# A change to a kernel

A Trainium2 kernel in Tile for eight cores. Each change is traced through the code before it is run; then its result is given, and at the end why.

## The inputs

From the reference program:

~~~python
D_MODEL = 1024
BATCH = 1
SEQ = 1024
DEPTH = 1
N_META = 16
ROPE_THETA = 500000.0
NORM_EPS = 1e-5
DA_HEADS = 8
DA_HEAD_DIM = 64
DA_V_DIM = 2 * DA_HEAD_DIM
DA_QK_WIDTH = DA_HEADS * 2 * DA_HEAD_DIM
DA_WIDTH = DA_HEADS * DA_V_DIM
DA_ROT_DIM = DA_HEAD_DIM // 4
Q_BLOCK = 128
GLA_HEADS = 4
GLA_KEY_DIM = D_MODEL // 2
GLA_VAL_DIM = D_MODEL
GLA_DK = GLA_KEY_DIM // GLA_HEADS
GLA_DV = GLA_VAL_DIM // GLA_HEADS
GLA_GATE_RANK = 16
GLA_GATE_NORMALIZER = 16.0
GLA_CHUNK = 64
IN_SPLITS = (DA_QK_WIDTH, DA_QK_WIDTH, DA_WIDTH, DA_WIDTH,
             GLA_KEY_DIM, GLA_KEY_DIM, GLA_VAL_DIM, GLA_VAL_DIM,
             GLA_GATE_RANK,
             D_MODEL, D_MODEL)
W_IN_COLS = 4 * 1024 + 512 + 512 + 1024 + 1024 + 16 + 2 * 1024
kernel_name = "hybrid_diffattn_gla_gated_block"
_drawn_inputs = setup_float32
def setup_float32(seed: int = 0) -> dict:
    key = jax.random.key(0)
    ks = jax.random.split(key, 17)
    f32 = jnp.float32
    n = lambda k, shape, s: jax.random.normal(k, shape, f32) * s
    return {
        "x": n(ks[0], (BATCH, SEQ, D_MODEL), 1.0),
        "meta_tokens": n(ks[1], (N_META, D_MODEL), 1.0),
        "norm_w": 1.0 + n(ks[2], (DEPTH, D_MODEL), 0.02),
        "w_in": n(ks[3], (DEPTH, D_MODEL, W_IN_COLS), D_MODEL ** -0.5),
        "lam_q1": n(ks[4], (DEPTH, DA_HEAD_DIM), 0.1),
        "lam_k1": n(ks[5], (DEPTH, DA_HEAD_DIM), 0.1),
        "lam_q2": n(ks[6], (DEPTH, DA_HEAD_DIM), 0.1),
        "lam_k2": n(ks[7], (DEPTH, DA_HEAD_DIM), 0.1),
        "da_subln_w": 1.0 + n(ks[8], (DEPTH, DA_V_DIM), 0.02),
        "gla_gate_w2": n(ks[9], (DEPTH, GLA_GATE_RANK, GLA_KEY_DIM), GLA_GATE_RANK ** -0.5),
        "gla_gate_b": n(ks[10], (DEPTH, GLA_KEY_DIM), 0.01),
        "gla_norm_w": 1.0 + n(ks[11], (DEPTH, GLA_DV), 0.02),
        "w_branch_a": n(ks[12], (DEPTH, DA_WIDTH, D_MODEL), DA_WIDTH ** -0.5),
        "w_branch_b": n(ks[13], (DEPTH, GLA_VAL_DIM, D_MODEL), GLA_VAL_DIM ** -0.5),
        "w_out": n(ks[14], (DEPTH, D_MODEL, D_MODEL), D_MODEL ** -0.5),
        "final_norm_w": 1.0 + n(ks[15], (D_MODEL,), 0.02),
    }
def setup_float32(seed=0):
    import zlib
    import numpy as np
    out = dict(_drawn_inputs(seed))
    spreads = {}
    factors = {'norm_w': 3.398,
     'lam_k1': 7.521,
     'lam_q2': 8.0,
     'lam_k2': 3.013,
     'da_subln_w': 34.987,
     'gla_gate_b': 27.094,
     'gla_norm_w': 28.973,
     'final_norm_w': 8.178}
    for name, (base, spread) in spreads.items():
        noise = np.random.default_rng([zlib.crc32(name.encode()), seed]).standard_normal(out[name].shape)
        drawn = base * np.exp(spread * noise) if base else spread * noise
        out[name] = __import__('jax').numpy.asarray(drawn.astype(out[name].dtype))
    for name, factor in factors.items():
        out[name] = (out[name] * factor).astype(out[name].dtype)
    return out
def setup_inputs():
    return {k: jnp.asarray(v).astype(jnp.bfloat16) for k, v in setup_float32(0).items()}
~~~

## The kernel

This version passes the check below. Parts that the changes do not touch are left out, as marked.

~~~python
import math
# ... lines 2 to 7 stand in the diff
    tile_mesh_alltoall_device,
)
AF = mybir.ActivationFunctionType
ALU = mybir.AluOpType
AX = mybir.AxisListType
F32 = mybir.dt.float32
BF16 = mybir.dt.bfloat16
GROUPS = [list(range(8))]
N_META = 16
LAM_INIT = 0.8 - 0.6 * math.exp(-0.3 * 0)
EPS = 1e-5
NEG = -1.0e30
def input_shard_spec():
    return {}
def _tables():
    i = np.arange(128)
    ident = np.eye(128)
    rot = np.zeros((128, 128))
    for base in (0, 64):
        for r in range(8):
            rot[base + 8 + r, base + r] = -1.0
            rot[base + r, base + 8 + r] = 1.0
    causal = np.where(i[None, :] <= i[:, None], 0.0, NEG)
    base16 = ((i[:, None] // 16 == i[None, :] // 16) & (i[:, None] <= i[None, :])).astype(float)
    consts = np.concatenate([ident, rot, causal, base16], axis=1)
    half = 8
# ... lines 34 to 42 left out
    trig = np.concatenate([cos, sin], axis=1)
# ... lines 44 to 50 left out
def kernel(tc, ins, outs):
    nc = tc.nc
    PE, V, S, G, SP = nc.tensor, nc.vector, nc.scalar, nc.gpsimd, nc.sync
# ... lines 54 to 61 left out
    pid = SP.partition_id()
    gh = pid // 2
    pe_pid = PE.partition_id()
    off = PE.snap((pe_pid % 2) * 512)
    from contextlib import ExitStack
    with ExitStack() as es:
        pool = es.enter_context(tc.sbuf_pool(name="sb", bufs=1))
        work = es.enter_context(tc.sbuf_pool(name="work", bufs=2))
        p_s = es.enter_context(tc.psum_pool(name="p_s", bufs=2))
        p_m = es.enter_context(tc.psum_pool(name="p_m", bufs=2))
        p_t = es.enter_context(tc.psum_pool(name="p_t", bufs=2))
        def mm_ps(shape, dtype=F32, name="mm"):
            return p_m.tile(shape, dtype, name=name, tag="mm")
        def at_ps(shape, dtype=F32, name="at"):
            return p_t.tile(shape, dtype, name=name, tag="at")
        consts = pool.tile([128, 512], BF16, name="consts")
        S.dma_start(out=consts[:], in_=c_d[:])
        ident, rot = consts[:, 0:128], consts[:, 128:256]
        causal, base16 = consts[:, 256:384], consts[:, 384:512]
        nw_b = pool.tile([128, 8], BF16, name="nw_b")
        S.dma_start(out=nw_b[:], in_=ins["norm_w"][0].rearrange("(k p) -> p k", p=128))
        xt = [pool.tile([128, 1024], BF16, name=f"xt{i}") for i in range(8)]
        for i in range(4):
            SP.dma_start(out=xt[i][:], in_=x[i * 128 : (i + 1) * 128, :])
        def load_cols(dst, col, width):
            SP.dma_start(out=dst, in_=w_in[:, bass.ds(col, width)].rearrange("(k p) c -> p k c", p=128))
        w_aq = pool.tile([128, 8, 128], BF16, name="w_aq")
        w_ak = pool.tile([128, 8, 128], BF16, name="w_ak")
        w_vz = pool.tile([128, 8, 256], BF16, name="w_vz")
        xm = pool.tile([128, 1024], BF16, name="xm")
        G.memset(xm[:], 0.0)
# ... lines 93 to 98 left out
        load_cols(w_ak[:], 1024 + pid * 128, 128)
        SP.dma_start(out=xm[112:128, :], in_=ins["meta_tokens"][:, :])
        for base in (0, 64):
            SP.dma_start(out=trig[base : base + 16, :], in_=t_d[base : base + 16, :])
        load_cols(w_aq[:], pid * 128, 128)
        for i in range(4, 8):
            SP.dma_start(out=xt[i][:], in_=x[i * 128 : (i + 1) * 128, :])
        w_lr = pool.tile([128, 8, 128], BF16, name="w_lr")
        G.memset(w_lr[:], 0.0)
        G.dma_start(out=w_lr[:, :, 0:16], in_=w_in[:, 7168:7184].rearrange("(k p) c -> p k c", p=128))
        w2b = pool.tile([128, 128], BF16, name="w2b")
        G.memset(w2b[:], 0.0)
        SP.dma_start(out=w2b[0:16, :], in_=ins["gla_gate_w2"][0][:, bass.ds(gh * 128, 128)])
        gb_b = pool.tile([128, 1], BF16, name="gb_b")
        SP.dma_start(out=gb_b[:], in_=ins["gla_gate_b"][0][bass.ds(gh * 128, 128)].unsqueeze(1))
        load_cols(w_vz[:, :, 0:128], 2048 + pid * 128, 128)
        load_cols(w_vz[:, :, 128:256], 3072 + pid * 128, 128)
        metamask = pool.tile([128, 1], F32, name="metamask")
        G.dma_start(out=metamask[:], in_=mm_d[:])
        lamv = pool.tile([128, 4, 64], BF16, name="lamv")
        for n, nm in enumerate(("lam_q1", "lam_q2", "lam_k1", "lam_k2")):
            G.dma_start(out=lamv[:, n, :], in_=ins[nm][0].partition_broadcast(128))
        sw_b = pool.tile([128, 3], BF16, name="sw_b")
        G.dma_start(out=sw_b[:, 0:1], in_=ins["da_subln_w"][0].unsqueeze(1))
        G.dma_start(out=sw_b[:, 1:3], in_=ins["gla_norm_w"][0].rearrange("(k p) -> p k", p=128))
# ... lines 124 to 131 left out
        SP.dma_start(out=sel[:], in_=sel_d[bass.ds(pid, 1)].rearrange("o p c -> (o p) c"))
        xo = pool.tile([128, 1024], BF16, name="xo")
        for i in range(8):
            SP.dma_start(out=xo[i * 16 : (i + 1) * 16, :], in_=x[bass.ds(pid * 16 + i * 128, 16), :])
        w_a = pool.tile([128, 8, 1024], BF16, name="w_a")
        w_b = pool.tile([128, 8, 1024], BF16, name="w_b")
        w_gt = pool.tile([128, 8, 256], BF16, name="w_gt")
        load_cols(w_gt[:, :, 0:128], 7184 + pid * 128, 128)
        load_cols(w_gt[:, :, 128:256], 8208 + pid * 128, 128)
        SP.dma_start(out=w_b[:], in_=ins["w_branch_b"][0].rearrange("(k p) c -> p k c", p=128))
        SP.dma_start(out=w_a[:], in_=ins["w_branch_a"][0].rearrange("(k p) c -> p k c", p=128))
        w_o = pool.tile([128, 8, 1024], BF16, name="w_o")
        SP.dma_start(out=w_o[:], in_=ins["w_out"][0].rearrange("(k p) c -> p k c", p=128))
        fw = pool.tile([128, 1024], BF16, name="fw")
        SP.dma_start(out=fw[:], in_=ins["final_norm_w"][:].partition_broadcast(128))
        S.preload_act_table_set("natural_log_exp_and_others")
        nhalf = pool.tile([128, 8], F32, name="nhalf")
        G.memset(nhalf[:], -0.5)
# ... lines 150 to 152 left out
        V.tensor_copy(identf[:], ident)
        wps = p_s.tile([128, 1024], F32, name="s_ps", tag="s_ps")
        for _ in range(10):
            PE.matmul(wps[:, 0:512], lhsT=warm[:, 0:128], rhs=warm[:], start=True, stop=True)
        def rsqrt_mean(ss, inv_n, name):
            a = work.tile([128, 1], F32, name="rs_a", bufs=4)
            r = work.tile([128, 1], F32, name="rs_r", bufs=4)
            G.tensor_scalar(out=a[:], in0=ss, scalar1=inv_n, scalar2=EPS, op0=ALU.mult, op1=ALU.add)
            G.tensor_tensor(r[:], a[:], nhalf[:, 0:1], ALU.pow)
            return r
        uT = pool.tile([128, 8, 1040], BF16, name="uT")
        ssx = pool.tile([128, 9], F32, name="ssx")
        rst = pool.tile([128, 9], F32, name="rst")
        Rb = pool.tile([128, 1040], F32, name="Rb")
        def sumsq(src, dst, on_act):
            if on_act:
                junk = work.tile([128, 1024], BF16, name="junk", bufs=1)
                S.activation(out=junk[:], in_=src, func=AF.Square, accum_out=dst)
            else:
                junk2 = work.tile([128, 1024], BF16, name="junk2", bufs=1)
                V.scalar_tensor_tensor(out=junk2[:], in0=src, scalar=1.0, in1=src, op0=ALU.mult, op1=ALU.mult, accum_out=dst)
        def row_scale(c0, c1):
            a = work.tile([128, 4], F32, name="rsx_a")
            G.tensor_scalar(out=a[:, 0 : c1 - c0], in0=ssx[:, c0:c1], scalar1=1.0 / 1024, scalar2=EPS, op0=ALU.mult, op1=ALU.add)
            G.tensor_tensor(rst[:, c0:c1], a[:, 0 : c1 - c0], nhalf[:, 0 : c1 - c0], ALU.pow)
            rp = mm_ps([128, 512])
            for c in range(c0, c1):
                PE.transpose(rp[:, (c - c0) * 128 : (c - c0 + 1) * 128], rst[:, c : c + 1].to_broadcast([128, 128]), identf[:])
            if c0 < 8:
                S.copy(out=Rb[:, c0 * 128 : c1 * 128], in_=rp[:])
            else:
                S.copy(out=Rb[:, 1024:1040], in_=rp[:, 112:128])
        flip = [0]
        def evac_scale(dst, src, scale):
            flip[0] ^= 1
            if flip[0]:
                V.tensor_scalar(out=dst, in0=src, scalar1=scale, scalar2=None, op0=ALU.mult)
            else:
                S.activation(out=dst, in_=src, func=AF.Copy, scale=scale)
        def evac_copy(dst, src):
            flip[0] ^= 1
            if flip[0]:
                V.tensor_copy(dst, src)
            else:
                S.copy(out=dst, in_=src)
        def make_uT(hf):
            for k in range(8):
                if k % 4 == 0:
                    ps4 = p_s.tile([128, 4, 512], BF16, name="uT_ps", tag="s_ps")
                for i in range(4):
                    PE.transpose(ps4[:, k % 4, i * 128 : (i + 1) * 128], xt[4 * hf + i][:, k * 128 : (k + 1) * 128], ident)
                evac_scale(uT[:, k, hf * 512 : (hf + 1) * 512], ps4[:, k % 4, :], nw[:, k : k + 1])
# ... lines 205 to 208 left out
        kT = pool.tile([128, 1040], BF16, name="kT")
        qz = [pool.tile([128, 1024], BF16, name=f"qz{m}") for m in range(2)]
        G.memset(qz[0][:], 0.0)
        G.memset(qz[1][:], 0.0)
        def proj_rope(w, c0, n, scale, is_q):
            ps = mm_ps([128, 512])
            for k in range(8):
                PE.matmul(ps[:, 0:n], lhsT=w[:, k, :], rhs=uT[:, k, c0 : c0 + n], start=(k == 0), stop=(k == 7))
            raw = work.tile([128, 512], BF16, name="raw")
            V.scalar_tensor_tensor(out=raw[:, 0:n], in0=ps[:, 0:n], scalar=scale, in1=Rb[:, c0 : c0 + n], op0=ALU.mult, op1=ALU.mult)
            ps2 = mm_ps([128, 512])
            PE.matmul(ps2[:, 0:n], lhsT=rot, rhs=raw[:, 0:n], start=True, stop=True)
            a = work.tile([128, 512], BF16, name="rope_a")
            G.tensor_tensor(a[:, 0:n], raw[:, 0:n], cos[:, c0 : c0 + n], ALU.mult)
            b = work.tile([128, 512], BF16, name="rope_b")
            V.tensor_tensor(b[:, 0:n], ps2[:, 0:n], sin[:, c0 : c0 + n], ALU.mult)
            if is_q:
                for m in range(2):
                    r = slice(64 * m, 64 * m + 64)
                    V.tensor_tensor(qz[m][r, c0 : c0 + n], a[r, 0:n], b[r, 0:n], ALU.add)
            else:
                V.tensor_tensor(kT[:, c0 : c0 + n], a[:, 0:n], b[:, 0:n], ALU.add)
        make_uT(0)
        ps = mm_ps([128, 8, 128], BF16)
        for k in range(8):
            PE.transpose(ps[:, k, :], xm[:, k * 128 : (k + 1) * 128], ident)
        V.tensor_tensor(uT[:, :, 1024:1040], ps[:, :, 112:128], nw[:].unsqueeze(2).to_broadcast([128, 8, 16]), ALU.mult)
        sumsq(xm[:], ssx[:, 8:9], True)
        row_scale(8, 9)
        proj_rope(w_ak, 0, 512, 1.0, False)
        proj_rope(w_aq, 0, 512, 0.125, True)
# ... lines 240 to 259 stand in the diff
        V.tensor_copy(Rg[:, 0:16], Rb[:, 1024:1040])
        V.tensor_copy(Rg[:, 16:528], Rb[:, bass.ds(voff, 512)])
        rg = pool.tile([128, 4], F32, name="rg")
        V.tensor_copy(rg[:], rst[:, bass.ds(vcol, 4)])
        rgh = pool.tile([128, 4], F32, name="rgh")
        V.tensor_scalar(out=rgh[:], in0=rg[:], scalar1=0.5, scalar2=None, op0=ALU.mult)
        lrT = pool.tile([128, 528], BF16, name="lrT")
        ps = p_s.tile([128, 1024], F32, name="s_ps", tag="s_ps")
        for k in range(8):
            PE.matmul(ps[:, 496:512], lhsT=w_lr[:, k, :], rhs=uT[:, k, 1024:1040], start=(k == 0), stop=(k == 7))
        for k in range(8):
            PE.matmul(ps[:, 512:1024], lhsT=w_lr[:, k, :], rhs=uT[:, k, bass.ds(off, 512)], start=(k == 0), stop=(k == 7))
        V.tensor_tensor(lrT[:], ps[:, 496:1024], Rg[:], ALU.mult)
# ... lines 273 to 278 stand in the diff
        ln_inst = S.activation(out=t_abs[:], in_=t_abs[:], func=AF.Ln, bias=1.0)
        lg = pool.tile([128, 528], F32, name="lg")
        V.tensor_scalar(out=lg[:], in0=gk_ps[:, 496:1024], scalar1=gb[:], scalar2=0.0, op0=ALU.add, op1=ALU.min)
        G.tensor_tensor(lg[:], lg[:], t_abs[:], ALU.subtract)
        ones = pool.tile([128, 528], BF16, name="ones")
# ... lines 284 to 312 stand in the diff
        zg = pool.tile([128, 4, 256], BF16, name="zg")
        ps = p_s.tile([128, 1024], F32, name="s_ps", tag="s_ps")
        for k in range(8):
            PE.matmul(ps[:, 496:512], lhsT=w_gk[:, k, :], rhs=uT[:, k, 1024:1040], start=(k == 0), stop=(k == 7))
        for k in range(8):
            PE.matmul(ps[:, 512:1024], lhsT=w_gk[:, k, :], rhs=uT[:, k, bass.ds(off, 512)], start=(k == 0), stop=(k == 7))
        V.tensor_tensor(gk[:], ps[:, 496:1024], Rg[:], ALU.mult)
        for n in range(5):
            ps = mm_ps([128, 512])
            for k in range(8):
                lhsT = uT[:, k, 912:1040] if n == 0 else uT[:, k, bass.ds(off + 128 * (n - 1), 128)]
                PE.matmul(ps[:, 0:256], lhsT=lhsT, rhs=w_g[:, k, 0:256], start=(k == 0), stop=(k == 7))
            evac_scale(vg[:, n, :], ps[:, 0:256], rmeta[:] if n == 0 else rg[:, n - 1 : n])
        ps = mm_ps([128, 512])
        for k in range(8):
            PE.matmul(ps[:], lhsT=w_gq[:, k, :], rhs=uT[:, k, bass.ds(off, 512)], start=(k == 0), stop=(k == 7))
        V.scalar_tensor_tensor(out=gq[:], in0=ps[:], scalar=128.0 ** -0.5, in1=Rg[:, 16:528], op0=ALU.mult, op1=ALU.mult)
        bm = bc[:, 0:16]
        br = bc[:, 16:528].rearrange("p (n t) -> p n t", t=128)
        bprev = bc[:, 15:527].rearrange("p (n t) -> p n t", t=128)[:, :, 0:1]
        blast = br[:, :, 127:128]
        gq3 = gq[:].rearrange("p (n t) -> p n t", t=128)
        gk3 = gk[:, 16:528].rearrange("p (n t) -> p n t", t=128)
        dif = pool.tile([128, 4, 128], F32, name="dif", tag="xt0")
        G.tensor_tensor(dif[:], br, bprev.to_broadcast([128, 4, 128]), ALU.subtract)
        eq = pool.tile([128, 4, 128], BF16, name="eq", tag="lg")
        S.activation(out=eq[:], in_=dif[:], func=AF.Exp, scale=1.0 / 16)
# ... lines 340 to 342 left out
        G.tensor_tensor(dif2[:], blast.to_broadcast([128, 4, 128]), br, ALU.subtract)
        ek = pool.tile([128, 4, 128], BF16, name="ek", tag="t_abs")
        S.activation(out=ek[:], in_=dif2[:], func=AF.Exp, scale=1.0 / 16)
        Ks = pool.tile([128, 5, 128], BF16, name="Ks")
        G.memset(Ks[:, 4, :], 0.0)
        V.tensor_tensor(Ks[:, 0:4, :], ek[:], gk3, ALU.mult)
        difm = pool.tile([128, 16], F32, name="difm")
        G.tensor_tensor(difm[:], bc[:, 15:16].to_broadcast([128, 16]), bm, ALU.subtract)
        ekm = pool.tile([128, 16], BF16, name="ekm")
        S.activation(out=ekm[:], in_=difm[:], func=AF.Exp, scale=1.0 / 16)
# ... lines 353 to 355 left out
        G.tensor_tensor(dd[:].unsqueeze(2), blast, bprev, ALU.subtract)
        S.activation(out=dcy[:], in_=dd[:], func=AF.Exp, scale=1.0 / 16)
        dst = pool.tile([128, 5], F32, name="dst")
        ds_ = pool.tile([128, 5], F32, name="ds_")
        G.tensor_tensor(ds_[:, 0:4].unsqueeze(2), bprev, bc[:, 15:16].unsqueeze(1).to_broadcast([128, 4, 1]), ALU.subtract)
        G.tensor_tensor(ds_[:, 4:5], bc[:, 527:528], bc[:, 15:16], ALU.subtract)
        S.activation(out=dst[:], in_=ds_[:], func=AF.Exp, scale=1.0 / 16)
        ps = mm_ps([128, 5, 128], BF16)
        for n in range(5):
            PE.transpose(ps[:, n, :], Ks[:, n, :], ident)
        K2 = pool.tile([128, 5, 128], BF16, name="K2")
        evac_copy(K2[:], ps[:])
        Sm = pool.tile([128, 256], F32, name="Sm")
        ps = mm_ps([128, 256])
        PE.matmul(ps[:], lhsT=K2[:, 4, :], rhs=vg[:, 0, :], start=True, stop=True)
        V.tensor_copy(Sm[:], ps[:])
        Sl = [None]
        for n in range(4):
            ps = mm_ps([128, 256])
            PE.matmul(ps[:], lhsT=K2[:, n, :], rhs=vg[:, n + 1, :], start=True, stop=True)
            sn = pool.tile([128, 256], F32, name=f"Sl{n + 1}")
            if n == 0:
                V.tensor_copy(sn[:], ps[:])
            else:
                V.scalar_tensor_tensor(out=sn[:], in0=Sl[n][:], scalar=dcy[:, n : n + 1], in1=ps[:], op0=ALU.mult, op1=ALU.add)
            Sl.append(sn)
        sfin = pool.tile([128, 256], BF16, name="sfin")
# ... lines 383 to 457 stand in the diff
        G.tensor_tensor(d16[:], b16, b16[:, :, 7:8].to_broadcast([128, 32, 16]), ALU.subtract)
        V.tensor_scalar(out=d16[:], in0=d16[:], scalar1=640.0, scalar2=-640.0, op0=ALU.min, op1=ALU.max)
        X0 = pool.tile([128, 512], BF16, name="X0", tag="ones")
        X1 = pool.tile([128, 512], BF16, name="X1", tag="lrT")
        d16f = d16[:].rearrange("p m t -> p (m t)")
        S.activation(out=X0[:], in_=d16f, func=AF.Exp, scale=1.0 / 16)
        S.activation(out=X1[:], in_=d16f, func=AF.Exp, scale=-1.0 / 16)
        V.tensor_tensor(X0[:], X0[:], gq[:], ALU.mult)
        V.tensor_tensor(X1[:], X1[:], gk[:, 16:528], ALU.mult)
        ps = mm_ps([128, 4, 128])
        for n in range(4):
            c = slice(n * 128, (n + 1) * 128)
            PE.matmul(ps[:, n, :], lhsT=X1[:, c], rhs=X0[:, c], start=True, stop=True)
        V.tensor_tensor(A[:], ps[:], base16.unsqueeze(1).to_broadcast([128, 4, 128]), ALU.mult)
        for h in (16, 32, 64):
            nb = 512 // (2 * h)
            bh = bc[:, 16:528].rearrange("p (m t) -> p m t", t=2 * h)
            ref = bh[:, :, h - 1 : h].to_broadcast([128, nb, h])
            dh = pool.tile([128, nb, 2 * h], F32, name=f"dh{h}", tag={16: "xt3", 32: "xt4", 64: "xt5"}[h])
            G.tensor_tensor(dh[:, :, 0:h], ref, bh[:, :, 0:h], ALU.subtract)
            G.tensor_tensor(dh[:, :, h:], bh[:, :, h:], ref, ALU.subtract)
            Xh = pool.tile([128, nb, 2 * h], BF16, name=f"Xh{h}")
            S.activation(out=Xh[:], in_=dh[:], func=AF.Exp, scale=1.0 / 16)
            gqh = gq[:].rearrange("p (m t) -> p m t", t=2 * h)
            gkh = gk[:, 16:528].rearrange("p (m t) -> p m t", t=2 * h)
            V.tensor_tensor(Xh[:, :, 0:h], Xh[:, :, 0:h], gkh[:, :, 0:h], ALU.mult)
            V.tensor_tensor(Xh[:, :, h:], Xh[:, :, h:], gqh[:, :, h:], ALU.mult)
            ps = mm_ps([128, 4, 64])
            per = nb // 4
            for n in range(4):
                blk = Xh[:, n * per : (n + 1) * per, :]
                PE.matmul(ps[:, n, :], lhsT=blk.rearrange("p m t -> p (m t)"), rhs=blk[:, :, h:], start=True, stop=True)
# ... lines 490 to 495 stand in the diff
                PE.matmul(ps[:, 0:256], lhsT=uT[:, k, bass.ds(off + 128 * n, 128)], rhs=w_g[:, k, 256:512], start=(k == 0), stop=(k == 7))
# ... lines 497 to 503 stand in the diff
            for hf in range(2):
                ps = mm_ps([128, 512], name="gate_ps")
                for k in range(8):
                    PE.matmul(ps[:], lhsT=w_gt[:, k, g * 128 : (g + 1) * 128], rhs=uT[:, k, hf * 512 : (hf + 1) * 512], start=(k == 0), stop=(k == 7))
                gs = work.tile([128, 512], F32, name="gs", tag="junk2", bufs=1)
                V.tensor_tensor(gs[:], ps[:], Rb[:, hf * 512 : (hf + 1) * 512], ALU.mult)
                tanh_insts.append(S.activation(
                    out=gtS[:, :, g, 4 * hf : 4 * hf + 4, :].rearrange("p r i j -> p i r j"),
                    in_=gs[:].rearrange("p (i r j) -> p i r j", i=4, r=8), func=AF.Tanh, scale=0.5))
        v_pid = V.partition_id()
        S0 = pool.tile([128, 256], F32, name="S0")
        V.tensor_scalar(out=S0[:], in0=srcv[:, bass.ds((v_pid // 2) * 2, 1), :].squeeze(1), scalar1=sel[:, 1:2], scalar2=None, op0=ALU.mult)
        V.scalar_tensor_tensor(out=S0[:], in0=Sm[:], scalar=sel[:, 0:1], in1=S0[:], op0=ALU.mult, op1=ALU.add)
        Sn = pool.tile([128, 4, 256], BF16, name="Sn", tag="w_ak")
        V.tensor_copy(Sn[:, 0, :], S0[:])
        for n in range(1, 4):
            V.scalar_tensor_tensor(out=Sn[:, n, :], in0=S0[:], scalar=dst[:, n : n + 1], in1=Sl[n][:], op0=ALU.mult, op1=ALU.add)
        og_ps = p_s.tile([128, 4, 256], F32, name="og_ps", tag="s_ps")
        ssg = pool.tile([128, 4], F32, name="ssg")
        rga = pool.tile([128, 4], F32, name="rga")
        for n in range(4):
            PE.matmul(og_ps[:, n, :], lhsT=A[:, n, :], rhs=vg[:, n + 1, :], start=True, stop=False)
            PE.matmul(og_ps[:, n, :], lhsT=Qs[:, n, :], rhs=Sn[:, n, :], start=False, stop=True)
            jk = work.tile([128, 256], BF16, name="jkg")
            S.activation(out=jk[:], in_=og_ps[:, n, :], func=AF.Square, accum_out=ssg[:, n : n + 1])
        G.tensor_scalar(out=rga[:], in0=ssg[:], scalar1=1.0 / 256, scalar2=EPS, op0=ALU.mult, op1=ALU.add)
        G.tensor_tensor(rga[:], rga[:], nhalf[:, 0:4], ALU.pow)
        G.tensor_tensor(rga[:], rga[:], rg[:], ALU.mult)
        oT = mm_ps([128, 2, 4, 128], BF16, name="ogT")
        for n in range(4):
            og = work.tile([128, 256], BF16, name="ogg")
            V.scalar_tensor_tensor(out=og[:], in0=og_ps[:, n, :], scalar=rga[:, n : n + 1], in1=zg[:, n, :], op0=ALU.mult, op1=ALU.mult)
            for vh in range(2):
                PE.transpose(oT[:, vh, n, :], og[:, vh * 128 : (vh + 1) * 128], ident)
        for vh in range(2):
# ... lines 539 to 548 stand in the diff
        obRv = sBR[:, :, 0:128].rearrange("p (h s) (v t) -> p h v s t", s=2, v=2)
        def branch(wt, rhs, gate, mdst, g2):
            ps = mm_ps([128, 4, 128], name="y_ps")
            for c in range(4):
                cb = g2 * 4 + c
# ... lines 554 to 566 stand in the diff
        h2 = pool.tile([128, 1024], F32, name="h2", tag="trig")
        sq = pool.tile([128, 2], F32, name="sq")
        for c in range(2):
            cs = slice(c * 512, (c + 1) * 512)
            ps = mm_ps([128, 512])
            for k in range(8):
                PE.matmul(ps[:], lhsT=mT[:, k, :], rhs=w_o[:, k, cs], start=(k == 0), stop=(k == 7))
            V.scalar_tensor_tensor(out=h2[:, cs], in0=ps[:], scalar=0.5, in1=xo[:, cs], op0=ALU.mult, op1=ALU.add)
            jk = work.tile([128, 512], BF16, name="jkf", tag="junk", bufs=1)
            S.activation(out=jk[:], in_=h2[:, cs], func=AF.Square, accum_out=sq[:, c : c + 1])
        sst = pool.tile([128, 1], F32, name="sst")
        G.tensor_tensor(sst[:], sq[:, 0:1], sq[:, 1:2], ALU.add)
# ... lines 579 to 589 stand in the diff
            tc.add_manual_dep(
                ti.ins, ln_inst.ins.name,
                mybir.DependencyInfo(mybir.DependencyClass.NoSync, mybir.DependencyReason.DATA),
                reason="one table switch",
            )
~~~

## The check

Each version is built for the chip and then run in the instruction-level simulator with its race detector on. The run must end, and the outputs must be finite and agree with the reference within bounds. A version can fail by a data race, a semaphore race, a deadlock, NaN or inf, wrong values, a read of memory that it has not written, or a refusal by the build. The simulator fills memory that was never written with NaN and refuses most reads of bytes that still belong to an earlier tile. Tile gives a tile its slot at its first write; tiles of one tag take their slots in the order in which the code first writes them, while other ready work may be reordered; a deadlock over slots is found when the kernel is built.

## Change 1, to the kernel above

~~~diff
--- before.py
+++ after.py
@@ -2,6 +2,7 @@
 import ml_dtypes
 import numpy as np
 import concourse.bass as bass
+from concourse.replica_groups import get_cc_xor_peer_info
 from concourse import mybir
 from concourse.kernels.custom_comms.mesh import (
     tile_mesh_allgather_device,
@@ -240,20 +241,6 @@
         make_uT(1)
         rmeta = pool.tile([128, 1], F32, name="rmeta")
         G.tensor_tensor(rmeta[:], rst[:, 8:9], metamask[:], ALU.mult)
-        gb = pool.tile([128, 1], F32, name="gb")
-        V.tensor_copy(gb[:], gb_b[:])
-        sw = pool.tile([128, 3], F32, name="sw")
-        V.tensor_scalar(out=sw[:, 0:1], in0=sw_b[:, 0:1], scalar1=0.5 * (1.0 - LAM_INIT), scalar2=None, op0=ALU.mult)
-        V.tensor_scalar(out=sw[:, 1:3], in0=sw_b[:, 1:3], scalar1=0.5, scalar2=None, op0=ALU.mult)
-        lp = pool.tile([128, 2, 64], F32, name="lp")
-        V.tensor_tensor(lp[:], lamv[:, 0:2, :], lamv[:, 2:4, :], ALU.mult)
-        ls = pool.tile([128, 2], F32, name="ls")
-        V.reduce_sum(out=ls[:], in_=lp[:], axis=AX.X)
-        le = pool.tile([128, 2], F32, name="le")
-        S.activation(out=le[:], in_=ls[:], func=AF.Exp)
-        neglam = pool.tile([128, 1], F32, name="neglam")
-        V.tensor_tensor(neglam[:], le[:, 1:2], le[:, 0:1], ALU.subtract)
-        V.tensor_scalar(out=neglam[:], in0=neglam[:], scalar1=-LAM_INIT, scalar2=None, op0=ALU.add)
         voff = V.snap((V.partition_id() % 2) * 512)
         vcol = V.snap((V.partition_id() % 2) * 4)
         Rg = pool.tile([128, 528], F32, name="Rg")
@@ -273,6 +260,8 @@
         gk_ps = p_s.tile([128, 1024], F32, name="s_ps", tag="s_ps")
         PE.matmul(gk_ps[:, 496:512], lhsT=w2b[:], rhs=lrT[:, 0:16], start=True, stop=True)
         PE.matmul(gk_ps[:, 512:1024], lhsT=w2b[:], rhs=lrT[:, 16:528], start=True, stop=True)
+        gb = pool.tile([128, 1], F32, name="gb")
+        V.tensor_copy(gb[:], gb_b[:])
         t_abs = pool.tile([128, 528], F32, name="t_abs")
         S.activation(out=t_abs[:], in_=gk_ps[:, 496:1024], func=AF.Abs, bias=gb[:])
         S.activation(out=t_abs[:], in_=t_abs[:], func=AF.Exp, scale=-1.0)
@@ -284,29 +273,112 @@
         G.memset(ones[:], 1.0)
         bc = pool.tile([128, 528], F32, name="bc")
         V.tensor_tensor_scan(out=bc[:], data0=ones[:], data1=lg[:], initial=0.0, op0=ALU.mult, op1=ALU.add)
-        proj_rope(w_ak, 512, 512, 1.0, False)
-        proj_rope(w_aq, 512, 512, 0.125, True)
-        proj_rope(w_ak, 1024, 16, 1.0, False)
         va = pool.tile([128, 9, 128], BF16, name="va")
         zs = pool.tile([128, 8, 128], BF16, name="zs")
         tanh_insts = []
         rsth = pool.tile([128, 8], F32, name="rsth")
         V.tensor_scalar(out=rsth[:], in0=rst[:, 0:8], scalar1=0.5, scalar2=None, op0=ALU.mult)
         def values(i):
-            ps = mm_ps([128, 512])
-            if i == 8:
-                for k in range(8):
-                    PE.matmul(ps[:, 0:128], lhsT=uT[:, k, 912:1040], rhs=w_vz[:, k, 0:128], start=(k == 0), stop=(k == 7))
-                V.tensor_scalar(out=va[:, 8, :], in0=ps[:, 0:128], scalar1=rmeta[:], scalar2=None, op0=ALU.mult)
-                return
+            ps = mm_ps([128, 512], name="v_ps")
+            c = 912 if i == 8 else i * 128
             for k in range(8):
-                PE.matmul(ps[:, 0:256], lhsT=uT[:, k, i * 128 : (i + 1) * 128], rhs=w_vz[:, k, :], start=(k == 0), stop=(k == 7))
-            S.activation(out=va[:, i, :], in_=ps[:, 0:128], func=AF.Copy, scale=rst[:, i : i + 1])
+                PE.matmul(ps[:, 0:128], lhsT=uT[:, k, c : c + 128], rhs=w_vz[:, k, 0:128], start=(k == 0), stop=(k == 7))
+            S.activation(out=va[:, i, :], in_=ps[:, 0:128], func=AF.Copy, scale=rmeta[:] if i == 8 else rst[:, i : i + 1])
+        def zgate(i):
+            ps = mm_ps([128, 512], name="z_ps")
+            for k in range(8):
+                PE.matmul(ps[:, 0:128], lhsT=uT[:, k, i * 128 : (i + 1) * 128], rhs=w_vz[:, k, 128:256], start=(k == 0), stop=(k == 7))
             th = work.tile([128, 128], BF16, name="th")
-            tanh_insts.append(S.activation(out=th[:], in_=ps[:, 128:256], func=AF.Tanh, scale=rsth[:, i : i + 1]))
-            V.scalar_tensor_tensor(out=zs[:, i, :], in0=th[:], scalar=1.0, in1=ps[:, 128:256], op0=ALU.add, op1=ALU.mult)
-        for i in (8, 0, 1, 2, 3, 4, 5, 6, 7):
+            tanh_insts.append(S.activation(out=th[:], in_=ps[:, 0:128], func=AF.Tanh, scale=rsth[:, i : i + 1]))
+            V.scalar_tensor_tensor(out=zs[:, i, :], in0=th[:], scalar=1.0, in1=ps[:, 0:128], op0=ALU.add, op1=ALU.mult)
+        oaS = pool.tile([128, 8, 8, 16], BF16, name="oaS")
+        o_sb = pool.tile([128, 8, 128], F32, name="o_sb", tag="w_vz")
+        ssa = pool.tile([128, 8], F32, name="ssa")
+        def attend(i):
+            nr = 128 * (i + 1)
+            E, l = [], work.tile([128, 2], F32, name="l", bufs=3)
+            for m in range(2):
+                q = qz[m][:, i * 128 : (i + 1) * 128]
+                s_ps = p_s.tile([128, 1024], F32, name="s_ps", tag="s_ps")
+                over = i == 7
+                n = nr if over else nr + 16
+                for c0 in range(0, n, 512):
+                    c1 = min(c0 + 512, n)
+                    r1 = min(c1, nr)
+                    if r1 > c0:
+                        PE.matmul(s_ps[:, c0:r1], lhsT=q, rhs=kT[:, c0:r1], start=True, stop=False, skip_group_check=True)
+                    if c1 > nr:
+                        PE.matmul(s_ps[:, nr:c1], lhsT=q, rhs=kT[:, 1024:1040], start=(r1 <= c0), stop=True, skip_group_check=True)
+                PE.matmul(s_ps[:, nr - 128 : nr], lhsT=ident, rhs=causal, start=False, stop=True, skip_group_check=True)
+                nm = work.tile([128, 1], F32, name="nm", bufs=4)
+                V.tensor_reduce(out=nm[:], in_=s_ps[:, 0:n], axis=AX.X, op=ALU.max, negate=True)
+                e = work.tile([128, 1040], BF16, name=f"E{m}")
+                if over:
+                    m_ps = at_ps([128, 512], name="m_ps")
+                    PE.matmul(m_ps[:, 0:16], lhsT=q, rhs=kT[:, 1024:1040], start=True, stop=True)
+                    nm2 = work.tile([128, 1], F32, name="nm2")
+                    V.tensor_reduce(out=nm2[:], in_=m_ps[:, 0:16], axis=AX.X, op=ALU.max, negate=True)
+                    V.tensor_tensor(nm[:], nm[:], nm2[:], ALU.min)
+                    l2 = work.tile([128, 1], F32, name="l2")
+                    S.activation(out=e[:, nr : nr + 16], in_=m_ps[:, 0:16], func=AF.Exp, bias=nm[:], accum_out=l2[:])
+                S.activation(out=e[:, 0:n], in_=s_ps[:, 0:n], func=AF.Exp, bias=nm[:], accum_out=l[:, m : m + 1])
+                if over:
+                    V.tensor_tensor(l[:, m : m + 1], l[:, m : m + 1], l2[:], ALU.add)
+                E.append(e)
+            rl = work.tile([128, 2], F32, name="rl", bufs=3)
+            V.reciprocal(rl[:], l[:])
+            D = work.tile([128, 2, 128], BF16, name="D")
+            V.tensor_scalar(out=D[:, 0, :], in0=ident, scalar1=rl[:, 0:1], scalar2=None, op0=ALU.mult)
+            V.tensor_scalar(out=D[:, 1, :], in0=ident, scalar1=rl[:, 1:2], scalar2=neglam[:], op0=ALU.mult, op1=ALU.mult)
+            blocks = [(j * 128, j) for j in range(i + 1)] + [(nr - 112, 8)]
+            PT = work.tile([128, 9, 128], BF16, name="PT")
+            for b0 in range(0, len(blocks), 4):
+                grp = blocks[b0 : b0 + 4]
+                pt_ps = at_ps([128, 4, 128], name="pt")
+                for g, (col, _) in enumerate(grp):
+                    PE.matmul(pt_ps[:, g, :], lhsT=E[0][:, col : col + 128], rhs=D[:, 0, :], start=True, stop=False)
+                    PE.matmul(pt_ps[:, g, :], lhsT=E[1][:, col : col + 128], rhs=D[:, 1, :], start=False, stop=True)
+                evac_copy(PT[:, b0 : b0 + len(grp), :], pt_ps[:, 0 : len(grp), :])
+            o_ps = at_ps([128, 512], name="o_ps")
+            for b, (_, vb) in enumerate(blocks):
+                PE.matmul(o_ps[:, 0:128], lhsT=PT[:, b, :], rhs=va[:, vb, :], start=(b == 0), stop=(b == len(blocks) - 1))
+            V.tensor_copy(o_sb[:, i, :], o_ps[:, 0:128])
+            jk = work.tile([128, 128], BF16, name="jk")
+            S.activation(out=jk[:], in_=o_ps[:, 0:128], func=AF.Square, accum_out=ssa[:, i : i + 1])
+        def attend_norm(i0, i1):
+            n = i1 - i0
+            a = work.tile([128, 4], F32, name="an_a")
+            r = work.tile([128, 4], F32, name="an_r")
+            G.tensor_scalar(out=a[:, 0:n], in0=ssa[:, i0:i1], scalar1=1.0 / 128, scalar2=EPS, op0=ALU.mult, op1=ALU.add)
+            G.tensor_tensor(a[:, 0:n], a[:, 0:n], nhalf[:, 0:n], ALU.pow)
+            G.tensor_tensor(r[:, 0:n], a[:, 0:n], rst[:, i0:i1], ALU.mult)
+            oT = mm_ps([128, 4, 128], BF16, name="oT")
+            for i in range(i0, i1):
+                og = work.tile([128, 128], BF16, name="og")
+                V.scalar_tensor_tensor(out=og[:], in0=o_sb[:, i, :], scalar=r[:, i - i0 : i - i0 + 1], in1=zs[:, i, :], op0=ALU.mult, op1=ALU.mult)
+                PE.transpose(oT[:, i - i0, :], og[:], ident)
+            evac_scale(oaS[:, :, i0:i1, :], oT[:, 0:n, :].rearrange("p i (r j) -> p r i j", r=8), sw[:, 0:1])
+        sw = pool.tile([128, 3], F32, name="sw")
+        V.tensor_scalar(out=sw[:, 0:1], in0=sw_b[:, 0:1], scalar1=0.5 * (1.0 - LAM_INIT), scalar2=None, op0=ALU.mult)
+        V.tensor_scalar(out=sw[:, 1:3], in0=sw_b[:, 1:3], scalar1=0.5, scalar2=None, op0=ALU.mult)
+        lp = pool.tile([128, 2, 64], F32, name="lp")
+        V.tensor_tensor(lp[:], lamv[:, 0:2, :], lamv[:, 2:4, :], ALU.mult)
+        ls = pool.tile([128, 2], F32, name="ls")
+        V.reduce_sum(out=ls[:], in_=lp[:], axis=AX.X)
+        le = pool.tile([128, 2], F32, name="le")
+        S.activation(out=le[:], in_=ls[:], func=AF.Exp)
+        neglam = pool.tile([128, 1], F32, name="neglam")
+        V.tensor_tensor(neglam[:], le[:, 1:2], le[:, 0:1], ALU.subtract)
+        V.tensor_scalar(out=neglam[:], in0=neglam[:], scalar1=-LAM_INIT, scalar2=None, op0=ALU.add)
+        for i in (8, 0, 1, 2, 3):
             values(i)
+        attend(3)
+        proj_rope(w_ak, 512, 512, 1.0, False)
+        proj_rope(w_aq, 512, 512, 0.125, True)
+        proj_rope(w_ak, 1024, 16, 1.0, False)
+        for i in (4, 5, 6, 7):
+            values(i)
+        attend(7)
         gq = pool.tile([128, 512], BF16, name="gq")
         gk = pool.tile([128, 528], BF16, name="gk")
         vg = pool.tile([128, 5, 256], BF16, name="vg")
@@ -383,75 +455,8 @@
         V.scalar_tensor_tensor(out=sfin[:], in0=Sm[:], scalar=dst[:, 4:5], in1=Sl[4][:], op0=ALU.mult, op1=ALU.add)
         srcv = pool.tile([128, 8, 256], BF16, name="srcv")
         tile_mesh_allgather_device(tc, srcv[:], sfin[:], "R p f -> S p R f", replica_groups=GROUPS)
-        oaS = pool.tile([128, 8, 8, 16], BF16, name="oaS")
-        o_sb = pool.tile([128, 8, 128], F32, name="o_sb", tag="w_vz")
-        ssa = pool.tile([128, 8], F32, name="ssa")
-        def attend(i):
-            nr = 128 * (i + 1)
-            E, l = [], work.tile([128, 2], F32, name="l", bufs=3)
-            for m in range(2):
-                q = qz[m][:, i * 128 : (i + 1) * 128]
-                s_ps = p_s.tile([128, 1024], F32, name="s_ps", tag="s_ps")
-                over = i == 7
-                n = nr if over else nr + 16
-                for c0 in range(0, n, 512):
-                    c1 = min(c0 + 512, n)
-                    r1 = min(c1, nr)
-                    if r1 > c0:
-                        PE.matmul(s_ps[:, c0:r1], lhsT=q, rhs=kT[:, c0:r1], start=True, stop=False, skip_group_check=True)
-                    if c1 > nr:
-                        PE.matmul(s_ps[:, nr:c1], lhsT=q, rhs=kT[:, 1024:1040], start=(r1 <= c0), stop=True, skip_group_check=True)
-                PE.matmul(s_ps[:, nr - 128 : nr], lhsT=ident, rhs=causal, start=False, stop=True, skip_group_check=True)
-                nm = work.tile([128, 1], F32, name="nm", bufs=4)
-                V.tensor_reduce(out=nm[:], in_=s_ps[:, 0:n], axis=AX.X, op=ALU.max, negate=True)
-                e = work.tile([128, 1040], BF16, name=f"E{m}")
-                if over:
-                    m_ps = at_ps([128, 512], name="m_ps")
-                    PE.matmul(m_ps[:, 0:16], lhsT=q, rhs=kT[:, 1024:1040], start=True, stop=True)
-                    nm2 = work.tile([128, 1], F32, name="nm2")
-                    V.tensor_reduce(out=nm2[:], in_=m_ps[:, 0:16], axis=AX.X, op=ALU.max, negate=True)
-                    V.tensor_tensor(nm[:], nm[:], nm2[:], ALU.min)
-                    l2 = work.tile([128, 1], F32, name="l2")
-                    S.activation(out=e[:, nr : nr + 16], in_=m_ps[:, 0:16], func=AF.Exp, bias=nm[:], accum_out=l2[:])
-                S.activation(out=e[:, 0:n], in_=s_ps[:, 0:n], func=AF.Exp, bias=nm[:], accum_out=l[:, m : m + 1])
-                if over:
-                    V.tensor_tensor(l[:, m : m + 1], l[:, m : m + 1], l2[:], ALU.add)
-                E.append(e)
-            rl = work.tile([128, 2], F32, name="rl", bufs=3)
-            V.reciprocal(rl[:], l[:])
-            D = work.tile([128, 2, 128], BF16, name="D")
-            V.tensor_scalar(out=D[:, 0, :], in0=ident, scalar1=rl[:, 0:1], scalar2=None, op0=ALU.mult)
-            V.tensor_scalar(out=D[:, 1, :], in0=ident, scalar1=rl[:, 1:2], scalar2=neglam[:], op0=ALU.mult, op1=ALU.mult)
-            blocks = [(j * 128, j) for j in range(i + 1)] + [(nr - 112, 8)]
-            PT = work.tile([128, 9, 128], BF16, name="PT")
-            for b0 in range(0, len(blocks), 4):
-                grp = blocks[b0 : b0 + 4]
-                pt_ps = at_ps([128, 4, 128], name="pt")
-                for g, (col, _) in enumerate(grp):
-                    PE.matmul(pt_ps[:, g, :], lhsT=E[0][:, col : col + 128], rhs=D[:, 0, :], start=True, stop=False)
-                    PE.matmul(pt_ps[:, g, :], lhsT=E[1][:, col : col + 128], rhs=D[:, 1, :], start=False, stop=True)
-                evac_copy(PT[:, b0 : b0 + len(grp), :], pt_ps[:, 0 : len(grp), :])
-            o_ps = at_ps([128, 512], name="o_ps")
-            for b, (_, vb) in enumerate(blocks):
-                PE.matmul(o_ps[:, 0:128], lhsT=PT[:, b, :], rhs=va[:, vb, :], start=(b == 0), stop=(b == len(blocks) - 1))
-            V.tensor_copy(o_sb[:, i, :], o_ps[:, 0:128])
-            jk = work.tile([128, 128], BF16, name="jk")
-            S.activation(out=jk[:], in_=o_ps[:, 0:128], func=AF.Square, accum_out=ssa[:, i : i + 1])
-        def attend_norm(i0, i1):
-            n = i1 - i0
-            a = work.tile([128, 4], F32, name="an_a")
-            r = work.tile([128, 4], F32, name="an_r")
-            G.tensor_scalar(out=a[:, 0:n], in0=ssa[:, i0:i1], scalar1=1.0 / 128, scalar2=EPS, op0=ALU.mult, op1=ALU.add)
-            G.tensor_tensor(a[:, 0:n], a[:, 0:n], nhalf[:, 0:n], ALU.pow)
-            G.tensor_tensor(r[:, 0:n], a[:, 0:n], rst[:, i0:i1], ALU.mult)
-            oT = mm_ps([128, 4, 128], BF16, name="oT")
-            for i in range(i0, i1):
-                og = work.tile([128, 128], BF16, name="og")
-                V.scalar_tensor_tensor(out=og[:], in0=o_sb[:, i, :], scalar=r[:, i - i0 : i - i0 + 1], in1=zs[:, i, :], op0=ALU.mult, op1=ALU.mult)
-                PE.transpose(oT[:, i - i0, :], og[:], ident)
-            evac_scale(oaS[:, :, i0:i1, :], oT[:, 0:n, :].rearrange("p i (r j) -> p r i j", r=8), sw[:, 0:1])
-        attend(7)
         attend(6)
+        attend(5)
         A = pool.tile([128, 4, 128], BF16, name="A")
         b16 = bc[:, 16:528].rearrange("p (m t) -> p m t", t=16)
         d16 = pool.tile([128, 32, 16], F32, name="d16", tag="xt2")
@@ -490,6 +495,10 @@
             for m in range(per):
                 r = slice(2 * h * m, 2 * h * m + h)
                 evac_copy(A[r, :, 2 * h * m + h : 2 * h * (m + 1)], ps[r, :, h * m : h * (m + 1)])
+        for i in range(8):
+            zgate(i)
+        attend(4)
+        attend_norm(4, 8)
         for n in range(4):
             ps = mm_ps([128, 512])
             for k in range(8):
@@ -497,7 +506,6 @@
             th = work.tile([128, 256], BF16, name="thg")
             tanh_insts.append(S.activation(out=th[:], in_=ps[:, 0:256], func=AF.Tanh, scale=rgh[:, n : n + 1]))
             V.scalar_tensor_tensor(out=zg[:, n, :], in0=th[:], scalar=1.0, in1=ps[:, 0:256], op0=ALU.add, op1=ALU.mult)
-        attend(5)
         sB = pool.tile([128, 8, 3 * 128], BF16, name="sB")
         gtS = sB[:, :, 128:384].rearrange("p r (g i j) -> p r g i j", g=2, i=8)
         for g in range(2):
@@ -539,10 +547,11 @@
             evac_scale(sB[:, :, vh * 64 : vh * 64 + 64].rearrange("p r (n j) -> p r n j", n=4), oT[:, vh, :, :].rearrange("p n (r j) -> p r n j", r=8), sw[:, 1 + vh : 2 + vh])
         sBR = pool.tile([128, 8, 384], BF16, name="sBR", tag="w_g")
         tile_mesh_alltoall_device(tc, sBR[:], sB[:], replica_groups=GROUPS)
-        attend(4)
-        attend_norm(4, 8)
-        attend(3)
         attend(2)
+        attend(1)
+        attend(0)
+        fin = pool.tile([128, 7, 1024], BF16, name="fin", tag="uT")
+        SP.dma_start(out=fin[:], in_=x[0:896, :].rearrange("(r p) d -> p r d", p=128))
         mT = pool.tile([128, 8, 128], BF16, name="mT", tag="w_aq")
         m_a = pool.tile([128, 8, 128], BF16, name="m_a", tag="xt6")
         m_b = pool.tile([128, 8, 128], BF16, name="m_b", tag="xt7")
@@ -554,13 +563,11 @@
                 for k in range(8):
                     PE.matmul(ps[:, c, :], lhsT=wt[:, k, cb * 128 : (cb + 1) * 128], rhs=rhs(k), start=(k == 0), stop=(k == 7))
             V.scalar_tensor_tensor(out=mdst[:, g2 * 4 : g2 * 4 + 4, :], in0=sBR[:, g2 * 4 : g2 * 4 + 4, gate], scalar=1.0, in1=ps[:], op0=ALU.add, op1=ALU.mult)
-        for g2 in range(2):
-            branch(w_b, lambda k: obRv[:, k // 2, k % 2, :, :], slice(256, 384), m_b, g2)
-        attend(1)
-        attend(0)
         attend_norm(0, 4)
         oaR = pool.tile([128, 8, 128], BF16, name="oaR", tag="xt1")
         tile_mesh_alltoall_device(tc, oaR[:], oaS[:].rearrange("p r i j -> p r (i j)"), replica_groups=GROUPS)
+        for g2 in range(2):
+            branch(w_b, lambda k: obRv[:, k // 2, k % 2, :, :], slice(256, 384), m_b, g2)
         for g2 in range(2):
             branch(w_a, lambda k: oaR[:, k, :], slice(128, 256), m_a, g2)
             V.tensor_tensor(mT[:, g2 * 4 : g2 * 4 + 4, :], m_a[:, g2 * 4 : g2 * 4 + 4, :], m_b[:, g2 * 4 : g2 * 4 + 4, :], ALU.add)
@@ -579,11 +586,29 @@
         r = rsqrt_mean(sst[:], 1.0 / 1024, "r")
         res = pool.tile([128, 1024], BF16, name="res", tag="xm")
         V.scalar_tensor_tensor(out=res[:], in0=h2[:], scalar=r[:], in1=fw[:], op0=ALU.mult, op1=ALU.mult)
-        fin = pool.tile([128, 8, 1024], BF16, name="fin", tag="uT")
-        tile_mesh_allgather_device(tc, fin[:], res[:], "R p f -> S p R f", replica_groups=GROUPS)
+        outv = out.rearrange("(i r j) d -> i r j d", i=8, r=8)
         for i in range(8):
-            SP.dma_start(
-                out=out[i * 128 : (i + 1) * 128, :].rearrange("(r j) d -> j r d", r=8),
+            (SP if i % 2 else S).dma_start(out=outv[i, 0], in_=res[i * 16 : (i + 1) * 16, :])
+        with tc.collective(replica_groups=GROUPS, shared_outs=[fin[:]], sems=1) as cc:
+            (recv,) = cc.sems
+            for arm in tc.SwitchCoreId([mybir.EngineType.Pool], n=128):
+                me = arm.logical % 8
+                chip = arm.logical - me
+                if me == 0:
+                    cc.wait_entry_barrier(synchronizes=[fin[:]])
+                    total = 0
+                    for r in range(1, 8):
+                        total += get_cc_xor_peer_info(chip + r, r, node_id_4=arm.node_id_4).peer_dma_mask.bit_count()
+                    cc.wait_inc(recv, total, acquire=[fin[:]])
+                else:
+                    peer = get_cc_xor_peer_info(arm.logical, me, node_id_4=arm.node_id_4)
+                    cc.remote_dma(
+                        fin[:, me - 1, :], res[:], remote_sem=recv,
+                        pid=peer.peer_pid, routing_id=peer.peer_routing_id, dma_engine_mask=peer.peer_dma_mask,
+                    )
+        for i in range(8):
+            (SP if i % 2 else S).dma_start(
+                out=outv[i, 1:8].rearrange("r j d -> j r d"),
                 in_=fin[i * 16 : (i + 1) * 16, :, :],
             )
         for ti in tanh_insts:
~~~

### Trace

1. The diff, hunk by hunk.
   - Import of `get_cc_xor_peer_info`.
   - `gb`, `sw`, `lp`, `ls`, `le`, `neglam` move later; `gb` lands before the `AF.Abs` activation.
   - `proj_rope` for columns 512..1023 and 1024..1039 moves down. `values` is split into `values` and `zgate` (tag `mm`, weight `w_vz`). `attend`, `attend_norm`, `oaS`, `o_sb` (tag `w_vz`) and `ssa` move up. Calls: `values` 8,0..3; `attend(3)`; three `proj_rope`; `values` 4..7; `attend(7)`.
   - After the all-gather: `attend(6)`, `attend(5)`.
   - After `A`: `zgate(0..7)`, `attend(4)`, `attend_norm(4, 8)`; the old `attend(5)` goes.
   - After the first all-to-all: `attend(2)`, `(1)`, `(0)`; `fin` becomes `[128, 7, 1024]` in tag `uT`, filled from `x`.
   - `attend_norm(0, 4)` and the second all-to-all go before branch b.
   - The last all-gather becomes remote DMAs into `fin` of core 0, with semaphore `recv`; output DMAs are split over SP and S.

2. Moved constants. `V.tensor_copy(gb[:], gb_b[:])` stands before `bias=gb[:]` and before `scalar1=gb[:]`. `neglam` is complete before `attend(3)` forms `D[:, 1, :]`. `sw` is first read in `attend_norm(4, 8)` and in the GLA tail, both later. All writers precede their readers.

3. `values`. For i = 8, c = 912, so `uT[:, k, 912:1040]` is read: columns 912..1023 come from `make_uT(1)`, 1024..1039 from the meta transpose. Scale `rmeta[:]` is `[128, 1]`, as `rst[:, i : i + 1]` is. For i = 0 and 3 the columns are 0..127 and 384..511. The output `va[:, i, :]` is 128 wide. ScalarE may read PSUM and write SBUF. Closed.

4. Does `attend(3)` find every operand written? It needs `qz`, `kT`, `va` blocks 0..3 and 8, and `neglam`.
   - `q = qz[m][:, 384:512]`: `proj_rope(w_aq, 0, 512, 0.125, True)` writes rows 64m..64m+63 and the memsets zero the rest.
   - nr = 512, `over` is False, n = 528.
   - First trip, c0 = 0: c1 = 512, r1 = 512, matmul into `s_ps[:, 0:512]` with `kT[:, 0:512]`, written by `proj_rope(w_ak, 0, 512, 1.0, False)`. `c1 > nr` is 512 > 512, false.
   - Last trip, c0 = 512: c1 = 528, r1 = 512, so the first branch is skipped and the second runs: `PE.matmul(s_ps[:, nr:c1], lhsT=q, rhs=kT[:, 1024:1040], start=(r1 <= c0), stop=True, ...)`, into columns 512..527.
   
   So the meta keys `kT[:, 1024:1040]` are read here.

5. Who writes `kT[:, 1024:1040]`, and when? `kT` is made by `pool.tile([128, 1040], BF16, name="kT")`; the memsets beside it touch only `qz[0]` and `qz[1]`. Its sole writer is the last line of `proj_rope`, `V.tensor_tensor(kT[:, c0 : c0 + n], a[:, 0:n], b[:, 0:n], ALU.add)`. With c0 = 0, n = 512 it writes 0..511; with c0 = 512, 512..1023; only c0 = 1024, n = 16 writes 1024..1039. Before the change that call preceded every `attend`. Now `proj_rope(w_ak, 1024, 16, 1.0, False)` is the third line after `attend(3)`. The omitted lines near here end before the `kT` line, so no writer hides between it and `attend(3)`.

6. Could a schedule put the write first? Tracing order makes the matmul the earlier access and the `V.tensor_tensor` the later one, a write after a read. Tile keeps that order, so the write waits for the matmul. On every schedule, both m = 0 and m = 1 of `attend(3)` read 16 columns that have no data. `kT` is not a retagged buffer, so nothing left over is lawfully there; the bytes are unwritten and the simulator holds NaN in them. Uncaught, the NaN would pass through the exponentials and `o_sb[:, 3, :]`. This is a certain fault.

7. Does `o_sb` in tag `w_vz` close a slot cycle first, at the build? Its first write is `V.tensor_copy(o_sb[:, i, :], o_ps[:, 0:128])` in `attend(3)`, while `w_vz` is still read by `values(4..7)` and `zgate(0..7)`. With one buffer the copy waits until `zgate(7)`.
   - Held meanwhile: `o_ps` of `attend(3)` in one of the two `at` slots, then `o_ps` of `attend(7)` in the other. `attend(7)` can still run `m_ps` twice and `pt` three times through the one free slot, each released by its evacuation.
   - `attend(6)` then stalls at its first `pt`.
   - `zgate` needs `mm` slots, `uT`, `w_vz`, `rsth`, `th` and `zs`, and its tanh the edge on `ln_inst`. Earlier `mm` tiles belong to `row_scale`, the meta transpose, `proj_rope`, `values`, GLA and `A`; none reads `o_sb`. The GLA `s_ps` tiles come before those of `attend(6)`, and those of `attend(7)` end at the exponential.
   
   The chain from `zgate(7)` back never reaches the held copy, so there is no cycle as long as ready work passes it. A risk remains only if the scheduler cannot pass so long a stretch.

8. `zgate`. It reads `w_vz[:, k, 128:256]` before the tag changes hands, writes all eight `zs` blocks, and precedes `attend_norm(4, 8)`. Its tanh instructions are appended to the list that gets the edge on `ln_inst`; `Ln` stands earlier and does not depend on them. Closed.

9. `attend_norm(4, 8)` reads `ssa` and `o_sb` blocks 4..7, written by `attend` 7, 6, 5 and 4, all above. `attend_norm(0, 4)` follows 3, 2, 1, 0. `sB` gets its gate before its all-to-all as before.

10. The final gather. `fin` takes tag `uT` after the last gate projection, and the tail reads no `uT`. It shrinks from 8 to 7 rows of 2 KiB per partition. Core r writes `fin[:, r - 1, :]`, r = 1..7, and `outv[i, 1:8]` reads rows 0..6 in the same order; `outv[i, 0]` comes from core 0's own `res`. Core 0 waits for the sum of the seven peers' mask bit counts. The entry barrier's signals sit inside the collective helper and are not printed, so nothing is concluded there. Other cores emit `x` rows, a finite value.

11. Weighing. The certain fault is the read of `kT[:, 1024:1040]` in `attend(3)` ahead of its only writer; it is met early, before any new collective. The `o_sb` slot wait is a lesser possibility at the build, with no cycle found. NaN is only the consequence of the unwritten read. The forecast is a failure by a read of memory never written.

Verdict before the run: it reads memory that it has not written, or goes out of bounds (chance of passing: 4 in 100).

### Result

The version read memory that it had not written, or went out of bounds.

~~~text
concourse.bass_interp.WorkerFailure: Worker process crashed during simulation: 1 (exit code 1), 2 (exit code 1), 3 (exit code 1), 4 (exit code 1), 5 (exit code 1), 6 (exit code 1), 7 (exit code 1), 8 (exit code 1)
Worker 1 raised RuntimeError: Attempt to read data for sbuf tensor kT_219 (id: 45) accessed memory that's uninitialized
(The other workers' errors are in this exception's `raised`, and on stderr.)
~~~

## Trying a fix

Steps 4 and 5 already found this fault: the message's `kT_219` is the tile named `kT`, read at columns 1024 to 1039 by `attend(3)`. The repair must place `proj_rope(w_ak, 1024, 16, 1.0, False)` before that call; no other printed `attend` has the slip.

~~~diff
--- before.py
+++ after.py
@@ -373,8 +373,8 @@
         for i in (8, 0, 1, 2, 3):
             values(i)
+        proj_rope(w_ak, 1024, 16, 1.0, False)
         attend(3)
         proj_rope(w_ak, 512, 512, 1.0, False)
         proj_rope(w_aq, 512, 512, 0.125, True)
-        proj_rope(w_ak, 1024, 16, 1.0, False)
         for i in (4, 5, 6, 7):
             values(i)
~~~

With the call moved, the meta keys are written before `attend(3)` reads them; their inputs `uT`, `Rb` and the trig columns are ready earlier. No tile is added, and the build already accepted the wait of `o_sb` for `w_vz`. The remaining risk is a second fault in the new gather into `fin`, where only the arm of core 0 calls `wait_entry_barrier`; the failed run never reached it. A pass is likelier. Chance of passing: 77 in 100.

The patched version passed the check.

The run confirms that the unwritten read is gone and that no second fault shows in the simulator; the patched version was not run on a chip. The patch cures the fault. It gives up only the place of the 16-column call behind `attend(3)`; the two 512-column calls still follow it. The call could also stand right after `proj_rope(w_ak, 0, 512, 1.0, False)`. The new gather passed with the rest, but no run tested it alone.

## Why change 1 failed

The rule on unwritten reads is the check's own: memory never written holds NaN, and a version can fail by such a read, as it does here by the matmul's of `kT`. Tile keeps a traced read ahead of a later traced write to the same bytes, so code order decides the case. Before the change, all three later `proj_rope` calls stood above the first `attend`. By the code a chip would be harmed too (not run): the scores of query rows 384 to 511 against the meta keys would use whatever bytes SBUF held.

The trace in hindsight. The forecast of the trace was right. Step 5 decided it, with the last trip worked out in step 4. The doubt of step 7, a slot wait of `o_sb` on `w_vz`, is settled: the failing version was built and reached simulation, and the patched version keeps those lines and passed. Step 10 left the entry barrier of the new collective open, since it rests on an unprinted helper. The repair does not touch that collective, and the patched version passed with it in the simulator; the failing run alone does not settle it.

To carry over. When a step is moved ahead of some of the calls that fill a buffer it reads piece by piece, list every range of the buffer that the step reads, such as the extra meta-key columns here, and find above the step the call that writes each range.
